# A change to a kernel

A Trainium2 kernel in Tile for eight cores. Each change is traced through the code before it is run; then its result is given, and at the end why.

## The inputs

From the reference program:

~~~python
D_MODEL = 1024
BATCH = 1
SEQ = 1024
DEPTH = 1
DEC_BATCH = 1
DEC_SEQ = 512
PAST_LEN = 128
ATTN_WIDTH = D_MODEL // 2
CONV_WIDTH = D_MODEL - ATTN_WIDTH
HEAD_DIM = 64
N_HEADS = ATTN_WIDTH // HEAD_DIM
N_KV_HEADS = 2
KV_GROUP = N_HEADS // N_KV_HEADS
KV_WIDTH = N_KV_HEADS * HEAD_DIM
IN_WIDTH = ATTN_WIDTH + 2 * KV_WIDTH + 2 * CONV_WIDTH
CONV_K = 31
GRID_W = 64
ROPE_THETA = 10000.0
AXIS_DIM = HEAD_DIM // 2
Q_BLOCK = 128
N_EXPERTS = 16
EXPERT_FF = 2 * D_MODEL
CAPACITY_FACTOR = 2
EPS = 1e-6
kernel_name = "hymba_attn_conformer_ec_moe_encoder"
_drawn_inputs = setup_float32
def setup_float32(seed: int = 0) -> dict:
    key = jax.random.key(0)
    ks = jax.random.split(key, 20)
    f32 = jnp.float32
    def nrm(k, shape, scale):
        return jax.random.normal(k, shape, f32) * scale
    def gain(k, shape):
        return 1.0 + 0.02 * jax.random.normal(k, shape, f32)
    return {
        "x_prompt": nrm(ks[0], (BATCH, SEQ, D_MODEL), 1.0),
        "x_sample": nrm(ks[1], (DEC_BATCH, DEC_SEQ, D_MODEL), 1.0),
        "attn_norm_g": gain(ks[2], (DEPTH, D_MODEL)),
        "w_in": nrm(ks[3], (DEPTH, D_MODEL, IN_WIDTH), D_MODEL ** -0.5),
        "q_norm_g": gain(ks[4], (DEPTH, HEAD_DIM)),
        "k_norm_g": gain(ks[5], (DEPTH, HEAD_DIM)),
        "conv_dw_w": nrm(ks[6], (DEPTH, CONV_K, CONV_WIDTH), CONV_K ** -0.5),
        "conv_dw_b": nrm(ks[7], (DEPTH, CONV_WIDTH), 0.02),
        "conv_ln_g": gain(ks[8], (DEPTH, CONV_WIDTH)),
        "conv_ln_b": nrm(ks[9], (DEPTH, CONV_WIDTH), 0.02),
        "attn_out_g": gain(ks[10], (DEPTH, ATTN_WIDTH)),
        "conv_out_g": gain(ks[11], (DEPTH, CONV_WIDTH)),
        "w_out": nrm(ks[12], (DEPTH, D_MODEL, D_MODEL), D_MODEL ** -0.5),
        "ffn_norm_g": gain(ks[13], (DEPTH, D_MODEL)),
        "w_router": nrm(ks[14], (DEPTH, D_MODEL, N_EXPERTS), D_MODEL ** -0.5),
        "w_gate": nrm(ks[15], (DEPTH, N_EXPERTS, D_MODEL, EXPERT_FF), D_MODEL ** -0.5),
        "w_up": nrm(ks[16], (DEPTH, N_EXPERTS, D_MODEL, EXPERT_FF), D_MODEL ** -0.5),
        "w_down": nrm(ks[17], (DEPTH, N_EXPERTS, EXPERT_FF, D_MODEL), EXPERT_FF ** -0.5),
    }
def setup_float32(seed=0):
    import zlib
    import numpy as np
    out = dict(_drawn_inputs(seed))
    spreads = {}
    factors = {'q_norm_g': 4.269,
     'k_norm_g': 3.853,
     'conv_ln_g': 4.043,
     'conv_ln_b': 4.695,
     'attn_out_g': 4.389,
     'conv_out_g': 4.23,
     'ffn_norm_g': 4.272}
    for name, (base, spread) in spreads.items():
        noise = np.random.default_rng([zlib.crc32(name.encode()), seed]).standard_normal(out[name].shape)
        drawn = base * np.exp(spread * noise) if base else spread * noise
        out[name] = __import__('jax').numpy.asarray(drawn.astype(out[name].dtype))
    for name, factor in factors.items():
        out[name] = (out[name] * factor).astype(out[name].dtype)
    return out
def setup_inputs():
    return {k: jnp.asarray(v).astype(jnp.bfloat16) for k, v in setup_float32(0).items()}
~~~

## The kernel

This version passes the check below. Parts that the changes do not touch are left out, as marked.

~~~python
import contextlib
import numpy as np
import concourse.bass as bass
import concourse.tile as tile
from concourse import mybir
F32 = mybir.dt.float32
BF = mybir.dt.bfloat16
FP = mybir.dt.float16
ACT = mybir.ActivationFunctionType
ALU = mybir.AluOpType
AX = mybir.AxisListType
ET = mybir.EngineType
GRP = [list(range(8))]
EPS = 1e-6
ALL8 = ("core_a", "core_b", "hbm")
KB = 1024
def input_shard_spec():
    return {
        "w_gate": (None, ALL8, None, None),
        "w_up": (None, ALL8, None, None),
        "w_down": (None, ALL8, None, None),
    }
def _rope_table():
    n = 1024
    row = np.repeat(np.arange(n // 64, dtype=np.float64), 64)
    col = np.tile(np.arange(64, dtype=np.float64), n // 64)
    inv = 10000.0 ** (-np.arange(0, 32, 2, dtype=np.float64) / 32)
    ang = np.concatenate([row[:, None] * inv, col[:, None] * inv], axis=-1)
    c, s = np.cos(ang), np.sin(ang)
    t = np.zeros((n, 128), np.float32)
# ... lines 31 to 35 left out
def _tables():
    p = np.arange(128)
    eye = np.eye(128, dtype=np.float32)
    iota = np.tile(p.astype(np.float32), (128, 1))
    i32 = (p[:, None] % 32 == np.arange(32)[None, :]).astype(np.float32)
    sel = np.zeros((128, 4, 8), np.float32)
    for j in range(4):
        for t in range(8):
            sel[4 * t + j, j, t] = 1.0
    c16 = np.concatenate([eye, iota, i32, sel.reshape(128, 32), p[:, None] + 128.0 * np.arange(8), np.tile(128.0 * (7 - np.arange(8)), (128, 1))], axis=1).astype(np.float16)
    tri = np.where(p[None, :] > p[:, None], 1e-37, 0.0).astype(np.float32)
    pair = (p[:, None] % 64 == p[None, :] % 64).astype(np.float32)
    c32 = np.concatenate([eye, tri, pair, np.ones((128, 128), np.float32)], axis=1)
    pc = np.zeros((8, 128, 8 + 256), np.float32)
    rope = _rope_table()
    for c in range(8):
# ... lines 52 to 64 left out
        pc[c, 64:128, 136:264] = rope[c * 64:(c + 1) * 64]
    return c16, c32, pc, np.arange(1024, dtype=np.float16)[None]
def kernel(tc, ins, outs):
    nc = tc.nc
# ... lines 69 to 76 left out
    with contextlib.ExitStack() as st:
        RG = st.enter_context(tc.tile_pool(name="RG", bufs=1))
        cst = st.enter_context(tc.tile_pool(name="cst", bufs=1))
        f2 = st.enter_context(tc.tile_pool(name="f2", bufs=8))
        sm = st.enter_context(tc.tile_pool(name="sm", bufs=4))
        ps = st.enter_context(tc.tile_pool(name="ps", bufs=8, space=bass.MemoryType.PSUM))
        dr = st.enter_context(tc.tile_pool(name="dr", bufs=1, space=bass.MemoryType.DRAM))
        st.enter_context(tc.manual_schedule(engines={ET.PE, ET.SP}))
        def R(shape, dt, name, kb):
            return RG.tile(shape, dt, name=name, offset=int(kb * KB))
        def T2(shape, dt, name):
            return f2.tile(shape, dt, name=name, tag="f2")
        def PS(shape, dt, name):
            return ps.tile(shape, dt, name=name, tag="b")
        def S(shape, name, dt=F32):
            n = int(np.prod(shape[1:])) * mybir.dt.size(dt)
            tag = 32 if n <= 32 else 64 if n <= 64 else 1024 if n > 512 else 512
            return sm.tile(shape, dt, name=name, tag=f"s{tag}", bufs=(24 if tag == 32 else 4))
        def rsq(out, ss, scale, eps, cols):
            t = S([128, cols], "rsq_t")
            p0 = out.start_partition()
            p = out.shape[0]
            tv = t[p0:p0 + p]
            pool.tensor_scalar(tv, ss, scale, eps, op0=ALU.mult, op1=ALU.add)
            pool.tensor_tensor(out, tv, nhalf[p0:p0 + p, 0:cols], op=ALU.pow)
# ... lines 102 to 106 left out
        c16 = cst.tile([128, 336], FP, name="c16")
        act.dma_start(out=c16[:], in_=c16_t[:, :])
        gx = cst.tile([128, 8], BF, name="gx")
        act.dma_start(out=gx[:], in_=ins["attn_norm_g"][0, :].rearrange("(k p) -> p k", p=128), allow_slow_non_contiguous=True)
        qkg = cst.tile([128, 2, 64], BF, name="qkg")
# ... lines 112 to 115 left out
        pcs = cst.tile([128, 264], F32, name="pcs")
# ... lines 117 to 127 left out
        c32 = cst.tile([128, 512], F32, name="c32")
# ... lines 129 to 137 left out
        dwb = cst.tile([128, 4], BF, name="dwb")
# ... lines 139 to 144 left out
        wr = cst.tile([128, 8, 16], BF, name="wr")
        sp.dma_start(out=wr[:], in_=ins["w_router"][0].rearrange("(k p) e -> p k e", p=128))
        wo = R([128, 8, 1024], BF, "wo", 124)
        def load_wo(k, n):
            sp.dma_start(out=wo[:, k:k + n], in_=ins["w_out"][0].rearrange("(k p) c -> p k c", p=128)[:, k:k + n])
        io = cst.tile([128, 1024], FP, name="io")
# ... lines 151 to 156 left out
        nhalf = cst.tile([128, 8], F32, name="nhalf")
        pool.memset(nhalf[:], -0.5)
        ones = cst.tile([128, 1], FP, name="ones")
        pool.memset(ones[:], 1.0)
        wch = {}
        ORDER = [(k, c) for c in range(4) for k in "gu"] + [("d", c) for c in range(4)]
        def load_chunk(e, i):
            kind, c = ORDER[i]
            t = R([128, 4096], BF, f"w{kind}{e}{c}", 8 * i)
            if kind == "d":
                v = t[:].rearrange("p (k c) -> p k c", k=16)
                src = ins["w_down"][0, e].rearrange("(k p) c -> p k c", p=128)[:, :, c * 256:(c + 1) * 256]
            else:
                v = t[:].rearrange("p (k c) -> p k c", k=8)
                w = ins["w_gate"] if kind == "g" else ins["w_up"]
                src = w[0, e].rearrange("(k p) c -> p k c", p=128)[:, :, c * 512:(c + 1) * 512]
            sp.dma_start(out=v, in_=src)
            wch[(e, kind, c)] = v
        identb = cst.tile([128, 128], BF, name="identb")
        dve.tensor_copy(identb[:], ident)
        gxf = cst.tile([128, 8], F32, name="gxf")
        dve.tensor_copy(gxf[:], gx[:])
        xT = R([128, 8, 2, 256], FP, "xT", 140)
        xn_ss = cst.tile([128, 4], F32, name="xn_ss")
        xn_rs = cst.tile([128, 4], F32, name="xn_rs")
        pts = [PS([128, 4, 256], BF, "pt") for _ in range(2)]
        def x_split(ti, xt):
            for k in range(8):
                pe.transpose(pts[k // 4][:, k % 4, ti * 128:(ti + 1) * 128], xt[:, k * 128:(k + 1) * 128], identb[:])
            for k in range(8):
                p = pts[k // 4][:, k % 4, ti * 128:(ti + 1) * 128]
                o = xT[:, k, :, ti * 128:(ti + 1) * 128]
                act.activation(o[:, 0, :], p, ACT.Copy, scale=gxf[:, k:k + 1])
                dve.scalar_tensor_tensor(o[:, 1, :], p, gxf[:, k:k + 1], o[:, 0, :], op0=ALU.mult, op1=ALU.subtract)
        ms = cst.tile([128, 4], F32, name="ms")
        eq = cst.tile([128, 2, 4], F32, name="eq")
        def x_norm(i, xt):
            junk = T2([128, 1024], BF, "junk")
            act.activation(junk[:], xt[:], ACT.Square, accum_out=xn_ss[:, i:i + 1])
            pool.tensor_scalar(ms[:, i:i + 1], xn_ss[:, i:i + 1], 1.0 / 1024, EPS, op0=ALU.mult, op1=ALU.add)
            pool.tensor_tensor(xn_rs[:, i:i + 1], ms[:, i:i + 1], nhalf[:, 0:1], op=ALU.pow)
            if i != 1:
                dve.tensor_scalar(eq[:, 0, i:i + 1], ms[:, i:i + 1], 64 * EPS, None, op0=ALU.mult)
                dve.tensor_scalar(eq[:, 1, i:i + 1], ms[:, i:i + 1], EPS, None, op0=ALU.mult)
        x_norm(0, x0)
        x_split(0, x0)
        rt = []
        for s in range(2):
            rp = ropes[s]
            t = cst.tile([128, 2, 2, 64], F32, name=f"rt{s}")
# ... lines 207 to 215 left out
        def rope(src, rows, nh, j, s, out, rs):
            T = rows.stop - rows.start
            raw = T2([128, nh * 64], F32, "raw")
            act.copy(raw[rows], src)
            r3 = raw[rows].rearrange("p (h d) -> p h d", d=64)
            t1 = T2([128, nh, 64], F32, "t1")
            dve.tensor_tensor(t1[rows], src.rearrange("p (h d) -> p h d", d=64),
                              rt[s][rows, j, 0, :].unsqueeze(1).to_broadcast([T, nh, 64]), op=ALU.mult)
            t2 = T2([128, nh, 64], F32, "t2")
            v2 = t2[rows].rearrange("p h (d two) -> p h d two", two=2)
            s2 = r3.rearrange("p h (d two) -> p h d two", two=2)
            b2 = rt[s][rows, j, 1, :].rearrange("p (d two) -> p d two", two=2)
            for o, eng in ((0, pool if nh > 2 else dve), (1, dve)):
                eng.tensor_tensor(v2[:, :, :, o], s2[:, :, :, 1 - o],
                                  b2[:, :, o].unsqueeze(1).to_broadcast([T, nh, 32]), op=ALU.mult)
            dve.tensor_tensor(t1[rows], t1[rows], t2[rows], op=ALU.add)
            dve.tensor_tensor(out, t1[rows], rs.unsqueeze(2).to_broadcast([T, nh, 64]), op=ALU.mult)
        KA, KB_, VA, qA, qB = [None] * 2, [None] * 2, [None] * 2, [None] * 2, [None] * 2
        AT = 76
        KA[0] = R([128, 2, 8, 128], FP, "KA0", AT)
# ... lines 236 to 242 left out
        qA[1] = cst.tile([128, 2, 4, 64], FP, name="qA1")
# ... lines 244 to 254 left out
        def k_side(s, src_k, src_v, vrows, T, rsi):
# ... lines 256 to 269 left out
            vs = cst.tile([128, 2, 129], FP, name=f"vs{s}")
# ... lines 271 to 274 left out
        def k_transpose(s, kh, kl, T):
            pka = PS([128, 2, T], FP, "pka")
            pkb = PS([64, 2, T], FP, "pkb")
            for h in range(2):
                pe.transpose(pka[:, h, :], kh[0:T, h, :, :].rearrange("p a d -> p (a d)"), ident[:T, :T])
            for h in range(2):
                pe.transpose(pkb[:, h, :], kl[0:T, h, :], ident[:T, :T])
            ka = R([128, 2, T], FP, f"ksa{s}", 152 + 0.5 * s)
            kb = R([64, 2, T], FP, f"ksb{s}", 153 + 0.5 * s)
            dve.tensor_copy(ka[:], pka[:])
            act.copy(kb[:], pkb[:])
            return ka, kb
        CW = ((0, 160, 128), (160, 96, 64))
        conv_pc = {}
        def conv_proj(s, c):
            lo, w, _ = CW[s]
            pc = PS([128, 2, 256], F32, "pc")
            for j, wt in enumerate((wcv, wcg)):
                n = 0
                for hl in range(2):
                    for k in range(8):
                        pe.matmul(pc[:, j, 0:w], lhsT=wt[:, k, c * 128:(c + 1) * 128], rhs=xT[:, k, hl, lo:lo + w],
                                  start=n == 0, stop=n == 15)
                        n += 1
            conv_pc[s, c] = pc
        Uhl = [R([128, 4, 2, 160], FP, "Uhl0", 148), R([128, 4, 2, 96], FP, "Uhl1", 150.5)]
        ud = [dr.tile([512, 320], FP, name="ud0"), dr.tile([512, 192], FP, name="ud1")]
        USH = [R([128, 16, 316], FP, "USH0", 52), R([128, 16, 188], FP, "USH1", 52 + 10112 / 1024)]
        def glu(s, c):
# ... lines 304 to 312 left out
            dve.scalar_tensor_tensor(u[:], th[:], 1.0, cr[:], op0=ALU.add, op1=ALU.mult)
            for o, i, n in (((16, 0, 144), (0, 144, 16)) if s == 0 else ((0, 0, 96),)):
                act.copy(Uhl[s][:, c, 0, o:o + n], u[:, i:i + n])
                (dve if s == 0 else pool).tensor_tensor(Uhl[s][:, c, 1, o:o + n], u[:, i:i + n], Uhl[s][:, c, 0, o:o + n], op=ALU.subtract)
            sp.dma_start(out=ud[s][c * 128:(c + 1) * 128], in_=Uhl[s][:, c].rearrange("p a t -> p (a t)"))
        def shift(s, c):
            n = 2 * CW[s][1] - 4
            src = ud[s][c * 128:(c + 1) * 128].rearrange("(g c) x -> c g x", c=32)
            for j in range(4):
                sp.dma_start(out=USH[s][32 * j:32 * j + 32, 4 * c:4 * c + 4, :], in_=src[:, :, j + 1:j + 1 + n])
        khP, klP, vsP = k_side(0, pkP[:, 0:128], pkP[:, 128:256], slice(0, 128), 128, 0)
        pqP = PS([128, 512], F32, "pq")
# ... lines 325 to 331 left out
        Rb = cst.tile([128, 256], F32, name="Rb")
# ... lines 333 to 335 left out
        for ti in range(2):
            D = S([128, 128], "D")
            dve.tensor_scalar(D[:], identf, xn_rs[:, 0:1] if ti == 0 else rsm[:], None, op0=ALU.mult)
            pe.matmul(pR[:, ti * 128:(ti + 1) * 128], lhsT=onesf, rhs=D[:], start=True, stop=True)
        dve.tensor_copy(Rb[:], pR[:])
        kaP, kbP = k_transpose(0, khP, klP, 128)
        with tc.collective(replica_groups=GRP, shared_outs=[KA[0][:], KB_[0][0:64], VA[0][:]], sems=2, stream="kp") as cc:
            r1, r2 = cc.sems
            i1 = cc.remote_dma_broadcast_einops(KA[0][:], kaP[:], remote_sem=r1, repeat="R p h t -> S p h R t")
            i2 = cc.remote_dma_broadcast_einops(KB_[0][0:64], kbP[:], remote_sem=r1, repeat="R p h t -> S p h R t")
            i3 = cc.remote_dma_broadcast_einops(VA[0][:].rearrange("p r h d -> p r (h d)"), vsP[:].rearrange("p h d -> p (h d)"),
                                                remote_sem=r2, repeat="R p f -> S p R f")
            cc.wait_inc(r1, i1 + i2, acquire=[KA[0][:], KB_[0][0:64]])
            cc.wait_inc(r2, i3, acquire=[VA[0][:]])
        def q_side(s, src, nh, rsi):
            sq = T2([128, nh * 64], F32, "sq")
            act.activation(sq[:], src, ACT.Square)
            ss = S([128, 8], "qss")
            dve.tensor_reduce(ss[:, 0:nh], sq[:].rearrange("p (h d) -> p h d", d=64), axis=AX.X, op=ALU.add)
            rs = S([128, 8], "qrs")
            rsq(rs[:, 0:nh], ss[:, 0:nh], 1.0, eq[:, 0, rsi:rsi + 1], nh)
            qf = T2([128, nh, 64], F32, "qf")
            rope(src, slice(0, 128), nh, 0, s, qf[:], rs[:, 0:nh])
            qh = T2([128, nh, 2, 64], FP, "qh")
            if s == 0:
                parts = ((slice(0, 128), slice(0, 4), 0), (slice(0, 128), slice(4, 8), 1))
            else:
                parts = ((slice(0, 64), slice(0, 4), 0), (slice(64, 128), slice(0, 4), 1))
            for rows, hs, hi in parts:
# ... lines 365 to 385 left out
        dwp = cst.tile([128, 16, 8], F32, name="dwp")
# ... lines 387 to 390 left out
        mx = cst.tile([128, 2, 8], F32, name="mx")
        dwbf = cst.tile([128, 4], F32, name="dwbf")
        dve.tensor_copy(dwbf[:], dwb[:])
        CV = [R([128, 4, 128], F32, "CV0", 120), R([128, 4, 64], F32, "CV1", 122)]
        def pass1(i):
            for b in range(2):
                for g in range(2):
                    h = g * 4 + i
                    pm = PS([128, 512], F32, "pm")
                    rows = slice(64 * g, 64 * g + 64)
                    pe.matmul(pm[:], lhsT=qA[0][rows, h, :], rhs=Kf[0][rows, g, b * 512:(b + 1) * 512], start=True, stop=True)
                    dve.reduce_max(mx[:, b, h:h + 1], pm[:], axis=AX.X)
# ... lines 403 to 430 left out
        for tg in range(8):
            (dve if tg == 5 else pool).tensor_tensor(Wd[:, tg], dwp[:, :, tg].unsqueeze(2).to_broadcast([128, 16, 32]),
                               i32.unsqueeze(1).to_broadcast([128, 16, 32]), op=ALU.mult)
        pass1(1)
        Vd = dr.tile([512, 258], FP, name="Vd")
        def kq_s():
            kaS, kbS = k_transpose(1, khS, klS, 64)
            with tc.collective(replica_groups=GRP, shared_outs=[KA[1][:], KB_[1][0:64], Vd[:]], sems=2, stream="ks") as cc:
                r1, r2 = cc.sems
                i1 = cc.remote_dma_broadcast_einops(KA[1][:], kaS[:], remote_sem=r1, repeat="R p h t -> S p h R t")
                i2 = cc.remote_dma_broadcast_einops(KB_[1][0:64], kbS[:], remote_sem=r1, repeat="R p h t -> S p h R t")
                i3 = cc.remote_dma_broadcast_einops(Vd[:], vsS[64:128].rearrange("p h d -> p (h d)"),
                                                    remote_sem=r2, repeat="R p f -> S (R p) f")
                cc.wait_inc(r1, i1 + i2, acquire=[KA[1][:], KB_[1][0:64]])
                cc.wait_inc(r2, i3, acquire=[Vd[:]])
        def q_s():
            pqb = PS([128, 4, 2, 64], FP, "pqb")
            for h in range(4):
                pe.transpose(pqb[:, h].rearrange("p g t -> p (g t)"), qhS[:, h].rearrange("p a d -> p (a d)"), ident)
            dve.tensor_copy(qA[1][:], pqb[:].rearrange("p i g t -> p g i t"))
            act.copy(qB[1][0:64, 0], pqb[0:64, :, 0, :])
            act.copy(qB[1][0:64, 1], pqb[64:128, :, 1, :])
# ... lines 453 to 495 left out
        PT = [R([128, 8, 512], FP, f"PT{g}", 100 + 8 * g) for g in range(2)]
# ... lines 497 to 499 left out
        def max_rows(g):
            pn = PS([128, 128], FP, "pn")
            pe.transpose(pn[64:68, :], nm[:, g * 4:(g + 1) * 4], ident, tile_position=(0, 64))
            dve.tensor_tensor(qB[0][64:68, g * 4:(g + 1) * 4, :], pn[64:68, :].unsqueeze(1).to_broadcast([4, 4, 128]),
                              pcs[64:68, 1:5].unsqueeze(2).to_broadcast([4, 4, 128]), op=ALU.mult)
        def scores(g, r):
            p = PS([128, 512], F32, "pst")
            pe.matmul(p[:], lhsT=Kf[0][:, g, r * 128:(r + 1) * 128],
                      rhs=qA[0][:, g * 4:(g + 1) * 4, :].rearrange("p h t -> p (h t)"), start=True, stop=False)
            pe.matmul(p[:], lhsT=Lf[0][0:68, g, r * 128:(r + 1) * 128],
                      rhs=qB[0][0:68, g * 4:(g + 1) * 4, :].rearrange("p h t -> p (h t)"), start=False, stop=True)
            act.activation(PT[g][:, r, :], p[:], ACT.Exp)
        pov = [None, None]
        def pv(g, r):
            if r == 0:
                pov[g] = PS([128, 4, 65], F32, "pov")
            for h in range(4):
                for hl in range(2):
                    w = 65 if hl == 0 else 64
                    pe.matmul(pov[g][:, h, 0:w], lhsT=PT[g][:, r, h * 128:(h + 1) * 128],
                              rhs=VA[0][:, r, g, 65 * hl:65 * hl + w],
                              start=(r == 0 and h == 0 and hl == 0), stop=(r == 7 and h == 3 and hl == 1), skip_group_check=True)
        at = [T2([128, 512], F32, "at") for _ in range(2)]
        def att_out(g):
            rc = S([128, 4], "rc")
            dve.reciprocal(rc[:], pov[g][:, :, 64])
            dve.tensor_tensor(at[0][:, g * 256:(g + 1) * 256].rearrange("p (h d) -> p h d", d=64),
                              pov[g][:, :, 0:64], rc[:].unsqueeze(2).to_broadcast([128, 4, 64]), op=ALU.mult)
        mxs = cst.tile([128, 2, 2], FP, name="mxs")
        def pass1_s():
            for ip in range(2):
                for g in range(2):
                    pm = PS([128, 512], F32, "pm")
                    rows = slice(64 * g, 64 * g + 64)
                    pe.matmul(pm[:], lhsT=qA[1][rows, g, 2 * ip:2 * ip + 2, :].rearrange("p i t -> p (i t)"),
                              rhs=Kf[1][rows, g, :], start=True, stop=True)
                    dve.reduce_max(mxs[:, g, ip:ip + 1], pm[:], axis=AX.X)
        def max_rows_s(g):
            pn = PS([128, 128], FP, "pn")
            pe.transpose(pn[64:66, :], mxs[:, g, :], ident, tile_position=(0, 64))
            dve.tensor_tensor(qB[1][64:66, g].rearrange("p (a b) t -> p a (b t)", a=2), pn[64:66, :].unsqueeze(1).to_broadcast([2, 2, 128]),
                              pcs[64:66, 5:7].unsqueeze(2).to_broadcast([2, 2, 128]), op=ALU.mult)
        def scores_s(g, r):
            p = PS([128, 256], F32, "pst")
            pe.matmul(p[:], lhsT=Kf[1][:, g, r * 128:(r + 1) * 128], rhs=qA[1][:, g].rearrange("p i t -> p (i t)"),
                      start=True, stop=False)
            pe.matmul(p[:], lhsT=Lf[1][0:66, g, r * 128:(r + 1) * 128], rhs=qB[1][0:66, g].rearrange("p i t -> p (i t)"),
                      start=False, stop=True)
            act.activation(PTs[:, r, g, :], p[:], ACT.Exp)
        povs = [None, None]
        def pv_s(g):
            povs[g] = PS([128, 2, 65], F32, "pov")
            n = 0
            for r in range(4):
                for ip in range(2):
                    for hl in range(2):
                        w = 65 if hl == 0 else 64
                        pe.matmul(povs[g][:, ip, 0:w], lhsT=PTs[:, r, g, ip * 128:(ip + 1) * 128],
                                  rhs=VA[1][:, r, g, 65 * hl:65 * hl + w], start=n == 0, stop=n == 15, skip_group_check=True)
# ... lines 559 to 565 left out
        def conv_post(s):
            T = 128 if s == 0 else 64
# ... lines 568 to 575 left out
            rsq(rl[:T], mv[:T, 1:2], 1.0, EPS, 1)
            yield
            z = T2([128, 512], F32, "z")
            dve.scalar_tensor_tensor(z[:T], pcv[:T], mv[:T, 0:1], gb[:T, 2, :], op0=ALU.subtract, op1=ALU.mult)
            dve.scalar_tensor_tensor(z[:T], z[:T], rl[:T], gb[:T, 3, :], op0=ALU.mult, op1=ALU.add)
            tz = T2([128, 512], F32, "tz")
            act.activation(tz[:T], z[:T], ACT.Tanh, scale=0.5)
            yield
            dve.scalar_tensor_tensor(z[:T], tz[:T], 1.0, z[:T], op0=ALU.add, op1=ALU.mult)
            cz[s] = z
            yield
        cz, hlv = {}, {}
        def split_norm(s, v, gi, eps):
            T = 128 if s == 0 else 64
# ... lines 590 to 593 left out
            rsq(rs[:T], ss[:T], 1.0 / 512, eps, 1)
            yield
            dve.scalar_tensor_tensor(v[:T], v[:T], rs[:T], gb[:T, gi, :], op0=ALU.mult, op1=ALU.mult)
            o = T2([128, 2, 512], FP, "hl")
            act.copy(o[:T, 0], v[:T])
            dve.tensor_tensor(o[:T, 1], v[:T], o[:T, 0], op=ALU.subtract)
            hlv[s, gi] = o
            yield
        mT = [R([128, 16, 128], FP, "mT0", 96), R([128, 16, 64], FP, "mT1", 152)]
        def mix_T(s, o, j):
            T = 128 if s == 0 else 64
            pa = PS([128, 8, T], FP, "pa")
            for hl in range(2):
                for k in range(4):
                    pe.transpose(pa[:, hl * 4 + k, :], o[:T, hl, k * 128:(k + 1) * 128], ident[:T, :T])
            (act.copy if j == 0 or s == 1 else dve.tensor_copy)(mT[s][:, 8 * j:8 * j + 8, :], pa[:])
        rowd = [dr.tile([3, 8, 128], F32, name="rd0"), dr.tile([3, 8, 64], F32, name="rd1")]
        hd = [dr.tile([1024, 1024], FP, name="hd0"), dr.tile([512, 1024], FP, name="hd1")]
        def step(g, n=1):
            for _ in range(n):
                next(g, None)
        def drain(g):
            for _ in g:
                pass
        rl, rsc = {}, {}
        SQ = ((1024, 128, 8), (512, 64, 4))
        def rank_load(e, s):
            n, cap, nt = SQ[s]
            col = S([128, 8], "col")
            flat = rowd[s][e].rearrange("r t -> (r t)")
            sp.dma_start(out=col[:, 0:nt], in_=flat.rearrange("(j p) -> p j", p=128), allow_slow_non_contiguous=True)
            row = R([128, n], F32, f"row{e}{s}", 100 + 4 * e if s == 0 else 116 + 2 * e)
            sp.dma_start(out=row[:], in_=flat.partition_broadcast(128))
            if e == 0:
                rsc[s] = S([128, 8], "rsc")
                sp.dma_start(out=rsc[s][:, 0:nt], in_=rowd[s][2].rearrange("r t -> (r t)").rearrange("(j p) -> p j", p=128),
                             allow_slow_non_contiguous=True)
            return row, col
        def router(s):
            T = 128 if s == 0 else 64
            x1 = X1[s]
            W = 1024 if s == 0 else 512
            pf = T2([128, 512], F32, "pf")
            hh = [T2([128, 2, 512], FP, "hh") for _ in range(W // 512)]
            ss = S([128, 2], "ss2")
            hT = [T2([128, 8, T], FP, "hT") for _ in range(2)]
            nb = W // 512
            pfs = [pf] + [T2([128, 512], F32, "pf") for _ in range(nb - 1)]
            share = tc.collective(replica_groups=GRP, shared_outs=[hd[s][:]], sems=1, stream=f"h{s}")
            cc = share.__enter__()
            inc = 0
            for b in range(nb):
                if s == 0:
                    dve.tensor_tensor(pfs[b][:], x1[:, b * 512:(b + 1) * 512], gff[:, b * 512:(b + 1) * 512], op=ALU.mult)
                else:
                    for v in range(2):
                        rows = slice(64 * v, 64 * v + 64)
                        dve.tensor_tensor(pfs[b][rows], x1[rows], gff[rows, v * 512:(v + 1) * 512], op=ALU.mult)
                act.copy(hh[b][:, 0], pfs[b][:])
            for b in range(nb):
                dve.tensor_tensor(hh[b][:, 1], pfs[b][:], hh[b][:, 0], op=ALU.subtract)
                for v in ((b,) if s == 0 else (0, 1)):
                    src = hh[b][:, 0, :] if s == 0 else hh[0][64 * v:64 * v + 64, 0, :]
                    inc += cc.remote_dma_broadcast_einops(hd[s][:, v * 512:(v + 1) * 512], src, remote_sem=cc.sems[0],
                                                          repeat="R p f -> S (R p) f")
            cc.wait_inc(cc.sems[0], inc, acquire=[hd[s][:]])
            share.__exit__(None, None, None)
            for hl in range(2):
                ph = PS([128, 8, T], FP, "ph")
                if s == 0:
                    for k in range(8):
                        pe.transpose(ph[:, k, :], hh[k // 4][:, hl, (k % 4) * 128:(k % 4 + 1) * 128], ident)
                    (act.copy if hl == 0 else dve.tensor_copy)(hT[hl][:], ph[:])
                else:
                    for k in range(4):
                        pe.transpose(ph[:, 2 * k:2 * k + 2, :].rearrange("p a t -> p (a t)"), hh[0][:, hl, k * 128:(k + 1) * 128], ident)
                    (act.copy if hl == 0 else dve.tensor_copy)(
                        hT[hl][:].rearrange("p (a k) t -> p a k t", a=2), ph[:].rearrange("p (k a) t -> p a k t", a=2))
            junk = T2([128, 1024], BF, "junk")
            act.activation(junk[:, 0:W], x1[:], ACT.Square, accum_out=ss[:, 0:1])
            if s == 1:
                pp = PS([128, 1], F32, "pp")
                pe.matmul(pp[:], lhsT=pair, rhs=ss[:, 0:1], start=True, stop=True)
                dve.tensor_copy(ss[:, 1:2], pp[:])
            rs = S([128, 1], "rs")
            rsq(rs[:], ss[:, (0 if s == 0 else 1):(1 if s == 0 else 2)], 1.0 / 1024, EPS, 1)
            yield
            pl = PS([128, 16], F32, "pl")
            n = 0
            for hl in range(2):
                for k in range(8):
                    pe.matmul(pl[:T], lhsT=hT[hl][:, k, :], rhs=wr[:, k, :], start=n == 0, stop=n == 15)
                    n += 1
            lm = S([128, 1], "lm")
            dve.reduce_max(lm[:T], pl[:T], axis=AX.X)
            nb_ = S([128, 1], "nb")
            dve.scalar_tensor_tensor(nb_[:T], lm[:T], -1.0, rs[:T], op0=ALU.mult, op1=ALU.mult)
            ex = S([128, 16], "ex")
            se = S([128, 1], "se")
            act.activation(ex[:T], pl[:T], ACT.Exp, bias=nb_[:T], scale=rs[:T], accum_out=se[:T])
            dve.reciprocal(se[:T], se[:T])
            af = S([128, 24], "af")
            a3 = af[:T].rearrange("p (s a) -> p s a", a=3)
            dve.tensor_scalar(a3[:, :, 0:2], ex[:T].rearrange("p (s a) -> p s a", a=2), se[:T], None, op0=ALU.mult)
            pool.tensor_copy(a3[:, :, 2:3], rs[:T].unsqueeze(1).to_broadcast([T, 8, 1]))
            yield
            paf = PS([24, T], F32, "paf")
            pe.transpose(paf[:], af[:T], identf[:T, :T])
            aT = S([24, 128], "aT")
            dve.tensor_copy(aT[:, 0:T], paf[:])
            with tc.collective(replica_groups=GRP, shared_outs=[rowd[s][:]], sems=1, stream=f"aff{s}") as cc:
                (r,) = cc.sems
                inc = cc.remote_dma_broadcast_einops(rowd[s][:], aT[:, 0:T], remote_sem=r, rearrange="R (S a) t -> S a R t")
                cc.wait_inc(r, inc, acquire=[rowd[s][:]])
            yield
            for e in range(2):
                rl[e, s] = rank_load(e, s)
                yield
        L = cst.tile([128, 6], F32, name="L")
        LA = cst.tile([128, 8, 6], F32, name="LA")
        xg = [[R([128, 8, 128], FP, "xgP0", 96), R([128, 8, 64], FP, "xgS0", 146)],
              [R([128, 8, 128], FP, "xgP1", 98), R([128, 8, 64], FP, "xgS1", 147)]]
        ac = [R([128, 16, 128], BF, "acP", 140), R([128, 16, 64], BF, "acS", 144)]
        xrs = {}
        mk = dr.tile([64, 8], FP, name="mk")
        def rank(e, s, rc):
            n, cap, nt = SQ[s]
            row, col = rc
            tg = S([128, 8, 3], "tg", FP)
            dve.tensor_copy(tg[:, 0:nt, 0], tokid[:, 0:nt])
            prk = PS([128, 8], F32, "prk")
            wins = S([128, 8], "wins")
            for i in range(nt):
                C = T2([128, n], FP, "C")
                dve.scalar_tensor_tensor(C[:, i * 128:(i + 1) * 128], row[:, i * 128:(i + 1) * 128], col[:, i:i + 1], tri,
                                         op0=ALU.subtract, op1=ALU.is_lt)
                if i < nt - 1:
                    dve.tensor_scalar(C[:, (i + 1) * 128:n], row[:, (i + 1) * 128:n], col[:, i:i + 1], None, op0=ALU.is_le)
                    junk = T2([128, n], FP, "junk")
                    act.activation(junk[:, (i + 1) * 128:n], C[:, (i + 1) * 128:n], ACT.Copy, accum_out=wins[:, i:i + 1])
                for j in range(i, nt):
                    pe.matmul(prk[:, j:j + 1], lhsT=C[:, j * 128:(j + 1) * 128], rhs=ones[:],
                              start=(i == 0 and j == 0), stop=(i == nt - 1 and j == nt - 1), skip_group_check=True)
                yield
            rk = S([128, 8], "rk")
            dve.tensor_tensor(rk[:, 0:nt - 1], later[:, 8 - nt:7], wins[:, 0:nt - 1], op=ALU.subtract)
            dve.tensor_tensor(rk[:, 0:nt - 1], rk[:, 0:nt - 1], prk[:, 0:nt - 1], op=ALU.add)
            dve.tensor_copy(rk[:, nt - 1:nt], prk[:, nt - 1:nt])
            dve.tensor_copy(tg[:, 0:nt, 1], col[:, 0:nt])
            dve.tensor_copy(tg[:, 0:nt, 2], rsc[s][:, 0:nt])
            OH = T2([128, nt, cap], FP, "OH")
            for j in range(nt):
                dve.tensor_scalar(OH[:, j, :], iota[:, 0:cap], rk[:, j:j + 1], None, op0=ALU.is_equal)
            yield
            pi = PS([128, 2, 3], F32, "pi")
            for j in range(nt):
                pe.matmul(pi[0:cap, 0, :], lhsT=OH[:, j, :], rhs=tg[:, j, :], start=j == 0, stop=j == nt - 1)
            ix = S([128, 1], "ix", mybir.dt.uint32)
            dve.tensor_copy(ix[0:cap], pi[0:cap, 0, 0:1])
            rsl = S([128, 1], "rsl")
            dve.tensor_copy(rsl[0:cap], pi[0:cap, 0, 2:3])
            dg = S([128, 128], "dg", FP)
            dve.tensor_scalar(dg[0:cap, 0:cap], ident[0:cap, 0:cap], rsl[0:cap], None, op0=ALU.mult)
            if s == 0:
                dve.tensor_copy(L[:, 2 * e:2 * e + 2], pi[:, 0, 0:2])
            else:
                rows = slice(64 * e, 64 * e + 64)
                for j in range(nt):
                    pe.matmul(pi[rows, 1, :], lhsT=OH[:, j, :], rhs=tg[:, j, :], start=j == 0, stop=j == nt - 1,
                              skip_group_check=True)
                dve.tensor_copy(L[rows, 4:6], pi[rows, 1, 0:2])
            xr = T2([128, 1024], FP, "xr")
            pool.indirect_dma_start(out=xr[0:cap, :], out_offset=None, in_=hd[s][:],
                                    in_offset=bass.IndirectOffsetOnAxis(ap=ix[0:cap, 0:1], axis=0))
            xrs[e, s] = xr
            yield
            for b in range(2):
                px = PS([128, 4, cap], F32, "px")
                for k in range(4):
                    pe.matmul(px[:, k, :], lhsT=xr[0:cap, (4 * b + k) * 128:(4 * b + k + 1) * 128], rhs=dg[0:cap, 0:cap],
                              start=True, stop=True)
                (act.copy if b == 0 else dve.tensor_copy)(xg[e][s][:, 4 * b:4 * b + 4], px[:])
            yield
        def gate_up(e, s, hook=lambda m: None):
            cap = SQ[s][1]
            per = 256 // cap
            for m0 in range(0, 16, per):
                pab = PS([128, 2, per, cap], F32, "pab")
                for i in range(per):
                    m = m0 + i
                    for j, kd in enumerate("gu"):
                        w = wch[(e, kd, m // 4)]
                        for k in range(8):
                            pe.matmul(pab[:, j, i, :], lhsT=w[:, k, (m % 4) * 128:(m % 4 + 1) * 128], rhs=xg[e][s][:, k, :],
                                      start=(j == 0 and i == 0 and k == 0), stop=(j == 1 and i == per - 1 and k == 7),
                                      skip_group_check=True)
                    hook(m)
                sl = S([128, per, cap], "sl")
                act.activation(sl[:], pab[:, 0], ACT.Silu)
                dve.tensor_tensor(ac[s][:, m0:m0 + per, :], sl[:], pab[:, 1], op=ALU.mult)
        Rp = [R([128, 2, 8, 64], BF, f"Rp{e}", 148 + 2 * e) for e in range(2)]
        Rs = R([128, 2, 8, 64], BF, "Rs", 158)
        def down_p(e, hook=lambda m: None):
            Op = T2([128, 2, 8, 64], BF, "Op")
            for a in range(2):
                py = PS([128, 512], F32, "py")
                for q in range(2):
                    for k in range(16):
                        pe.matmul(py[:, q * 256:(q + 1) * 256], lhsT=ac[0][:, k, :], rhs=wch[(e, "d", 2 * a + q)][:, k, :],
                                  start=(q == 0 and k == 0), stop=(q == 1 and k == 15), skip_group_check=True)
                    hook(2 * a + q)
                f = py[:].rearrange("p (s f) -> p s f", s=8)
                act.copy(Op[:, a, 0:4], f[:, 0:4])
                dve.tensor_copy(Op[:, a, 4:8], f[:, 4:8])
                with tc.collective(replica_groups=GRP, shared_outs=[Rp[e][:, a]], sems=1, stream="down") as cc:
                    (r,) = cc.sems
                    i1 = cc.remote_dma_broadcast_einops(Rp[e][:, a], Op[:, a], remote_sem=r, rearrange="R p S f -> S p R f")
                    cc.wait_inc(r, i1, acquire=[Rp[e][:, a]])
                yield
        def down_s(e, hook=lambda a: None):
            rs_ = Rs[64 * e:64 * e + 64]
            for a in range(2):
                Os = T2([64, 8, 64], BF, "Os")
                py = PS([128, 256], F32, "pys")
                for k in range(16):
                    for v in range(2):
                        pe.matmul(py[64 * v:64 * v + 64, :], lhsT=ac[1][:, k, :], rhs=wch[(e, "d", 2 * a + v)][:, k, :],
                                  start=k == 0, stop=k == 15)
                hook(a)
                act.copy(Os[:, 0:4], py[0:64, :].rearrange("p (s f) -> p s f", s=4))
                dve.tensor_copy(Os[:, 4:8], py[64:128, :].rearrange("p (s f) -> p s f", s=4))
                with tc.collective(replica_groups=GRP, shared_outs=[rs_[:, a]], sems=1, stream="down") as cc:
                    (r,) = cc.sems
                    inc = cc.remote_dma_broadcast_einops(rs_[:, a], Os[:], remote_sem=r, rearrange="R p S f -> S p R f")
                    cc.wait_inc(r, inc, acquire=[rs_[:, a]])
        X1 = [R([128, 1024], F32, "X1p", 112), R([128, 512], F32, "X1s", 152)]
        pmP, pmS = [None, None], []
        def out_mm_p(hh, kk, wk, first, last):
            if first:
                pmP[hh] = PS([128, 512], F32, "pmP")
            for hl in range(2):
                for k in range(4):
                    pe.matmul(pmP[hh][:], lhsT=mT[0][:, kk + hl * 4 + k, :], rhs=wo[:, wk + k, hh * 512:(hh + 1) * 512],
                              start=(first and hl == 0 and k == 0), stop=(last and hl == 1 and k == 3))
        def out_mm_s(kk, wk, first, last):
            if first:
                pmS.append(PS([128, 512], F32, "pmS"))
            for hl in range(2):
                for k in range(4):
                    for v in range(2):
                        pe.matmul(pmS[0][64 * v:64 * v + 64, :], lhsT=mT[1][:, kk + hl * 4 + k, :],
                                  rhs=wo[:, wk + k, v * 512:(v + 1) * 512], start=(first and hl == 0 and k == 0),
                                  stop=(last and hl == 1 and k == 3))
        conv(0, 3)
        max_rows(0)
        pass1_s()
        for r in range(3):
            scores(0, r)
        conv(1, 0)
        conv(1, 1)
        max_rows_s(0)
# ... lines 855 to 862 left out
        cp1 = conv_post(1)
        step(cp1)
        for r in range(3, 6):
            scores(0, r)
        step(cp1)
        pv_s(0)
        pv_s(1)
        sao1 = split_norm(1, at[1], 0, EPS)
        step(sao1)
        cp0 = conv_post(0)
        step(cp0)
        step(cp1)
        sco1 = split_norm(1, cz[1], 1, 4 * EPS)
        step(sco1)
        for r in range(6, 8):
            scores(0, r)
        step(sao1)
        step(cp0)
        for i in range(7, 9):
            load_chunk(0, i)
        for r in range(4):
            pv(0, r)
        mix_T(1, hlv[1, 0], 0)
        step(sco1)
        for r in range(2):
            scores(1, r)
        out_mm_s(0, 0, True, False)
        step(cp0)
        mix_T(1, hlv[1, 1], 1)
        for r in range(2, 4):
# ... lines 893 to 901 left out
        sco0 = split_norm(0, cz[0], 1, 4 * EPS)
        step(sco0)
        for r in range(4):
            pv(1, r)
        next(r1)
        for r in range(6, 8):
            scores(1, r)
        step(sco0)
        next(r1)
        for r in range(4, 8):
            pv(1, r)
        att_out(1)
        sao0 = split_norm(0, at[0], 0, EPS)
        step(sao0)
        mix_T(0, hlv[0, 1], 1)
        next(r1)
        st.enter_context(tc.manual_schedule(engines={ET.Pool}))
        step(sao0)
        out_mm_p(0, 8, 4, True, False)
        next(r1)
        mix_T(0, hlv[0, 0], 0)
        out_mm_p(1, 8, 4, True, False)
        load_chunk(0, 9)
        add = lambda hh: dve.tensor_tensor(X1[0][:, hh * 512:(hh + 1) * 512], pmP[hh][:], xrP[:, hh * 512:(hh + 1) * 512], op=ALU.add)
        out_mm_p(0, 0, 0, False, True)
        out_mm_p(1, 0, 0, False, True)
        with tc.manual_schedule(engines={ET.DVE}):
            add(0)
            rank01 = rank(0, 1, rl[0, 1])
            step(rank01, 4)
            add(1)
            r0 = router(0)
            next(r0)
            next(r0)
            step(rank01)
            next(r0)
            step(rank01)
        next(r0)
        load_chunk(0, 10)
        load_chunk(0, 11)
        drain(r0)
        drain(r1)
        step(rank01)
        rank00 = rank(0, 0, rl[0, 0])
        r10 = rank(1, 0, rl[1, 0])
        r11 = rank(1, 1, rl[1, 1])
        def bg0(m):
            if 4 <= m < 13 or m == 15:
                step(rank00)
        gate_up(0, 1, bg0)
        down_s(0, lambda a: step(r10, 2))
        drain(rank00)
        XDp = R([128, 8, 2, 64], F32, "XDp", 154)
        xd1 = dr.tile([512, 2, 64], F32, name="xd1")
        with tc.collective(replica_groups=GRP, shared_outs=[XDp[:], xd1[:]], sems=1, stream="res") as cc:
            (r,) = cc.sems
            inc = 0
            for a in range(2):
                inc += cc.remote_dma_broadcast_einops(XDp[:, :, a, :], X1[0][:, a * 512:(a + 1) * 512].rearrange("p (s f) -> p s f", s=8),
                                                      remote_sem=r, rearrange="R p S f -> S p R f")
                inc += cc.remote_dma_broadcast_einops(xd1[:, a, :], X1[1][64 * a:64 * a + 64].rearrange("p (s f) -> p s f", s=8),
                                                      remote_sem=r, rearrange="R p S f -> S (R p) f")
            cc.wait_inc(r, inc, acquire=[XDp[:], xd1[:]])
        def bg(m):
            if m < 6:
                step(r10)
            elif m < 12:
                step(r11)
        with tc.manual_schedule(engines={ET.DVE}):
            gate_up(0, 0, bg)
        for i in range(8):
            load_chunk(1, i)
        with tc.collective(replica_groups=GRP, shared_outs=[LA[:]], sems=1, stream="lists") as cc:
            (r,) = cc.sems
            inc = cc.remote_dma_broadcast_einops(LA[:], L[:], remote_sem=r, repeat="R p f -> S p R f")
            cc.wait_inc(r, inc, acquire=[LA[:]])
        drain(down_p(0))
        drain(r10)
        drain(r11)
        for i in range(8, 12):
            load_chunk(1, i)
        Gp = [R([128, 8, 1024], FP, "Gp0", 100), R([128, 8, 1024], FP, "Gp1", 124)]
        Gs = R([128, 8, 512], FP, "Gs", 116)
        accP = [PS([128, 4, 2, 64], F32, f"acc{i}") for i in range(2)]
        accS = PS([128, 4, 2, 64], F32, "accS")
        def gmat(G, n, c, r):
            dve.tensor_scalar(G[:, r, :], io[:, 0:n], LA[:, r, c:c + 1], LA[:, r, c + 1:c + 2], op0=ALU.is_equal, op1=ALU.mult)
        def combine_p(e, halves):
            for b in range(2):
                for t in range(4):
                    lo = (b * 4 + t) * 128
                    for r in range(8):
                        pe.matmul(accP[b][:, t, halves], lhsT=Gp[e][:, r, lo:lo + 128], rhs=Rp[e][:, halves, r, :],
                                  start=(e == 0 and t == 0 and r == 0), stop=(e == 1 and t == 3 and r == 7), skip_group_check=True)
        def combine_s(a):
            for t in range(4):
                for r in range(8):
                    pe.matmul(accS[:, t, a], lhsT=Gs[:, r, t * 128:(t + 1) * 128], rhs=Rs[:, a, r, :],
                              start=(a == 0 and t == 0 and r == 0), stop=(a == 1 and t == 3 and r == 7), skip_group_check=True)
        ya = [R([128, 8, 8, 64], BF, "ya0", 100), R([128, 8, 8, 64], BF, "ya1", 108)]
        yas = [R([128, 4, 8, 64], BF, "yas0", 0), R([128, 4, 8, 64], BF, "yas1", 4)]
        def out_p(a):
            yb = T2([128, 8, 64], BF, "yb")
            for b in range(2):
                dve.tensor_tensor(yb[:, 4 * b:4 * b + 4], accP[b][:, :, a, :], XDp[:, 4 * b:4 * b + 4, a, :], op=ALU.add)
            with tc.collective(replica_groups=GRP, shared_outs=[ya[a][:]], sems=1, stream=f"out{a}") as cc:
                (r,) = cc.sems
                inc = cc.remote_dma_broadcast_einops(ya[a][:], yb[:], remote_sem=r, repeat="R p t f -> S p t R f")
                cc.wait_inc(r, inc, acquire=[ya[a][:]])
            sp.dma_start(out=outs[0][0].rearrange("(t p) c -> p t c", p=128)[:, :, a * 512:(a + 1) * 512],
                         in_=ya[a][:].rearrange("p t r f -> p t (r f)"))
        def out_s(a):
            ys = T2([128, 4, 64], BF, "ys")
            dve.tensor_tensor(ys[:], accS[:, :, a, :], xds[:, :, a, :], op=ALU.add)
            with tc.collective(replica_groups=GRP, shared_outs=[yas[a][:]], sems=1, stream=f"outs{a}") as cc:
                (r,) = cc.sems
                inc = cc.remote_dma_broadcast_einops(yas[a][:], ys[:], remote_sem=r, repeat="R p t f -> S p t R f")
                cc.wait_inc(r, inc, acquire=[yas[a][:]])
            sp.dma_start(out=outs[1][0].rearrange("(t p) c -> p t c", p=128)[:, :, a * 512:(a + 1) * 512],
                         in_=yas[a][:].rearrange("p t r f -> p t (r f)"))
        xds = T2([128, 4, 2, 64], F32, "xds")
        sp.dma_start(out=xds[:], in_=xd1[:].rearrange("(t p) v f -> p t v f", p=128))
        def gm(m):
            if m < 8:
                gmat(Gp[0], 1024, 0, m)
            else:
                gmat(Gp[1], 1024, 2, m - 8)
                gmat(Gs, 512, 4, m - 8)
# ... lines 1030 to 1034 left out
        def half_b(m):
            if m == 7:
                combine_p(1, slice(1, 2))
                out_p(1)
        gate_up(1, 1, half_b)
        down_s(1)
        for a in range(2):
            combine_s(a)
            out_s(a)
~~~

## The check

Each version is built for the chip and then run in the instruction-level simulator with its race detector on. The run must end, and the outputs must be finite and agree with the reference within bounds. A version can fail by a data race, a semaphore race, a deadlock, NaN or inf, wrong values, a read of memory that it has not written, or a refusal by the build. The simulator fills memory that was never written with NaN and refuses most reads of bytes that still belong to an earlier tile. Tile gives a tile its slot at its first write; tiles of one tag take their slots in the order in which the code first writes them, while other ready work may be reordered; a deadlock over slots is found when the kernel is built.

## Change 1, to the kernel above

~~~diff
--- before.py
+++ after.py
@@ -639,9 +639,12 @@
             hT = [T2([128, 8, T], FP, "hT") for _ in range(2)]
             nb = W // 512
             pfs = [pf] + [T2([128, 512], F32, "pf") for _ in range(nb - 1)]
-            share = tc.collective(replica_groups=GRP, shared_outs=[hd[s][:]], sems=1, stream=f"h{s}")
-            cc = share.__enter__()
-            inc = 0
+            def share(v):
+                src = hh[v][:, 0, :] if s == 0 else hh[0][64 * v:64 * v + 64, 0, :]
+                dst = hd[s][:, v * 512:(v + 1) * 512]
+                with tc.collective(replica_groups=GRP, shared_outs=[dst], sems=1, stream=f"h{s}{v}") as cc:
+                    inc = cc.remote_dma_broadcast_einops(dst, src, remote_sem=cc.sems[0], repeat="R p f -> S (R p) f")
+                    cc.wait_inc(cc.sems[0], inc, acquire=[dst])
             for b in range(nb):
                 if s == 0:
                     dve.tensor_tensor(pfs[b][:], x1[:, b * 512:(b + 1) * 512], gff[:, b * 512:(b + 1) * 512], op=ALU.mult)
@@ -652,12 +655,10 @@
                 act.copy(hh[b][:, 0], pfs[b][:])
             for b in range(nb):
                 dve.tensor_tensor(hh[b][:, 1], pfs[b][:], hh[b][:, 0], op=ALU.subtract)
-                for v in ((b,) if s == 0 else (0, 1)):
-                    src = hh[b][:, 0, :] if s == 0 else hh[0][64 * v:64 * v + 64, 0, :]
-                    inc += cc.remote_dma_broadcast_einops(hd[s][:, v * 512:(v + 1) * 512], src, remote_sem=cc.sems[0],
-                                                          repeat="R p f -> S (R p) f")
-            cc.wait_inc(cc.sems[0], inc, acquire=[hd[s][:]])
-            share.__exit__(None, None, None)
+            for v in range(1 if s == 0 else 2):
+                share(v)
+            if s == 0:
+                yield
             for hl in range(2):
                 ph = PS([128, 8, T], FP, "ph")
                 if s == 0:
@@ -705,6 +706,8 @@
                 (r,) = cc.sems
                 inc = cc.remote_dma_broadcast_einops(rowd[s][:], aT[:, 0:T], remote_sem=r, rearrange="R (S a) t -> S a R t")
                 cc.wait_inc(r, inc, acquire=[rowd[s][:]])
+            if s == 0:
+                share(1)
             yield
             for e in range(2):
                 rl[e, s] = rank_load(e, s)
@@ -810,7 +813,7 @@
                     i1 = cc.remote_dma_broadcast_einops(Rp[e][:, a], Op[:, a], remote_sem=r, rearrange="R p S f -> S p R f")
                     cc.wait_inc(r, i1, acquire=[Rp[e][:, a]])
                 yield
-        def down_s(e, hook=lambda a: None):
+        def down_s(e, hook=lambda a, k: None):
             rs_ = Rs[64 * e:64 * e + 64]
             for a in range(2):
                 Os = T2([64, 8, 64], BF, "Os")
@@ -819,7 +822,7 @@
                     for v in range(2):
                         pe.matmul(py[64 * v:64 * v + 64, :], lhsT=ac[1][:, k, :], rhs=wch[(e, "d", 2 * a + v)][:, k, :],
                                   start=k == 0, stop=k == 15)
-                hook(a)
+                    hook(a, k)
                 act.copy(Os[:, 0:4], py[0:64, :].rearrange("p (s f) -> p s f", s=4))
                 dve.tensor_copy(Os[:, 4:8], py[64:128, :].rearrange("p (s f) -> p s f", s=4))
                 with tc.collective(replica_groups=GRP, shared_outs=[rs_[:, a]], sems=1, stream="down") as cc:
@@ -932,10 +935,11 @@
             add(1)
             r0 = router(0)
             next(r0)
+            step(rank01)
             next(r0)
             step(rank01)
             next(r0)
-            step(rank01)
+            next(r0)
         next(r0)
         load_chunk(0, 10)
         load_chunk(0, 11)
@@ -946,10 +950,15 @@
         r10 = rank(1, 0, rl[1, 0])
         r11 = rank(1, 1, rl[1, 1])
         def bg0(m):
-            if 4 <= m < 13 or m == 15:
+            if m >= 10:
                 step(rank00)
+        def bd0(a, k):
+            if a == 0 and k in (2, 4, 7, 12):
+                step(rank00)
+            elif a == 1 and k in (3, 6, 9, 12):
+                step(r10)
         gate_up(0, 1, bg0)
-        down_s(0, lambda a: step(r10, 2))
+        down_s(0, bd0)
         drain(rank00)
         XDp = R([128, 8, 2, 64], F32, "XDp", 154)
         xd1 = dr.tile([512, 2, 64], F32, name="xd1")
~~~

### Trace

1. The hunks in order.
   - (a) `router`: one collective over `hd[s][:]` on stream `h{s}` becomes `share(v)`, one per 512-column half, on stream `h{s}{v}` with one semaphore.
   - (b) For s=0 only `share(0)` runs early, followed by a new `yield`; for s=1 both halves run at once.
   - (c) `share(1)` for s=0 moves behind the `rowd` collective, so `hh[1]` (tag f2) lives longer.
   - (d) The `down_s` hook moves into the k loop as `hook(a, k)`, with a new default.
   - (e) The `rank01`/`r0` steps are reordered in the DVE block.
   - (f) `bg0` starts at m=10; `bd0` steps `rank00` and `r10`.

2. Operands of `share`. For s=0, v=0 the source is `hh[0][:, 0, :]`, shape [128,512] FP, and the destination is `hd[0][:, 0:512]`, with 8 ranks of 128 rows giving 1024 rows. For v=1 the source is `hh[1][:, 0, :]` and the columns are 512:1024. For s=1 the source is rows 64v..64v+63 of `hh[0]`, and 8 × 64 = 512 rows match `hd[1]`. Together the halves cover all that the old loop wrote. `hh[v][:, 0]` is written by `act.copy(hh[b][:, 0], pfs[b][:])` in the loop above. The name `cc` is bound inside `share`, and the later `cc` of `rowd` is separate. Shapes and names hold.

3. Semaphores. Could two increments meet one wait? Each half has its own collective, its own `cc.sems[0]` and its own stream name, and waits for exactly its own `inc`. Formerly one wait took the sum of two. The streams `h00`, `h01`, `h10` and `h11` each open once, so no generation repeats. For s=1 the two collectives may overlap in time, but each full count guards only its own columns. The Trainium skill's DMA page warns that two DMAs in flight on one semaphore can satisfy a wait early; separate semaphores avoid that.

4. Could a gather read `hd` before a half lands? The reader is `in_=hd[s][:]` in `rank`, over the whole tile. For s=1 both `share` calls sit before the first yield of `r1`, and `rank01` is built later. For s=0 `share(1)` is in the segment that ends at the yield after `rowd`. `rank00` and `r10` are created after `drain(r0)`, so both `acquire` lists come earlier in the program than every read of `hd[0]`. Their union is the full row, hence no unwritten column is gathered.

5. Count the yields of `r0`: after `share(0)` (1), after `rs` (2), after `a3` (3), after `rowd` and `share(1)` (4), `rank_load` e=0 (5), e=1 (6). Inside the DVE block four `next(r0)` run, reaching yield 4. The `next(r0)` after it gives `rank_load(0,0)`, and the drain gives e=1, so `rl[0,0]` and `rl[1,0]` exist when used. `r1` gets no new yield, since `if s == 0: yield`, so its `next` calls land as before.

6. Count `rank01`, nt=4: four loop yields from `step(rank01, 4)`, then step 5 builds `OH`, step 6 does `pi`, `ix` and the gather, and the last `step(rank01)` after `drain(r1)` does `px`. Three single steps remain in total. `px` still writes `xg[0][1]` before `gate_up(0, 1, bg0)`.

7. Does the longer life of `hh[1]` exhaust f2, with 8 slots? First writes in code order from `r0`: pf0, hh0, pf1, hh1, OH, hT0, hT1, junk, xr. Before `xr`, pf0 and pf1 are freed by the two subtractions into `hh[b][:, 1]`, which stand ahead on DVE. hh0 is freed by the transposes and `share(0)`. OH ends with the `pi` matmuls. hh1 itself waits only for `share(1)`, and no f2 tile is first written between `xr` and that call. The next are `rank00`'s `C` tiles, behind it. The preceding `C`/`junk` tiles of `rank01` need only PE matmuls and ACT copies already issued. No slot is held by work behind its own claimant.

8. Does the new order on PE, DVE and Pool form a cycle? DVE: `add(1)`, products and subtractions, `rk` and `OH`, the `hT[1]` copy, `ix`/`dg`/`L`, `nb`. PE: `prk`, the `ph` transposes, `pi`, `pl`, `paf`. `OH` needs `prk`, earlier on PE; `pi` needs `OH`, earlier on DVE; `pl` needs `hT`, ahead of `pi` on DVE. Pool: `rsq`, the gather, the `a3` copy. The gather needs `ix` and `hd[1]`, and `hd[1]` was sent in `r1`'s first segment by every core, ahead of this point. Thus nothing waits on later work.

9. Small tags. `dg` of `rank01` is 256 bytes (s512, 4 slots) and now precedes `af` (96 bytes) and `aT` (512 bytes): three live at most from these. `tg` (48 bytes) and `ex` (64 bytes) share s64, with two live. PSUM: `prk` is freed at step 5, before the two `ph` tiles, and `pi` is freed before `pl` is needed. These fit in 8 banks.

10. Now `rank00`, nt=8: `bg0` steps at m=10..15, six loop trips. `bd0` with a=0 gives k=2 and 4 (trips 6 and 7), k=7 (`OH`), k=12 (gather), ten in all. `drain(rank00)` does `px` before `gate_up(0, 0, bg)`. With a=1 `r10` gets four steps, equal to the former two times two, so the six steps in `bg` meet the same trips.

11. Is `py` damaged by foreign matmuls inside its accumulation? `prk` and `pi` are other tiles of tag b, each in its own bank. The Trainium skill's PSUM page says `first_mm` clears only the output's own bank over the quadrants written. `py` itself keeps start at k=0 for each 64-row half, in separate quadrants. The inserted matmuls wait on DVE work that does not need `py`, so PE proceeds.

12. Slots there: `xr` of `rank00` stays live until the drain, while `Os` and eight `C`/`junk` tiles of `r10` pass. Each `C` and `junk` is released by its own matmuls and ACT copy, and `Os` by its send. With `xr` and one `Os` held, six slots circulate. Does anything need `px` first? No; the matmuls of `r10` read only `C` and `ones`. PSUM holds `pys`, `prk` and `pi`, well within 8.

13. Callers of `down_s`: `down_s(0, bd0)` takes two arguments, and `down_s(1)` uses `lambda a, k: None`. `conv_post`, `split_norm` and the lines creating `r1` are partly left out and carry no changed call that is visible.

14. Weighing: no fault is found. The riskiest access is the late read of `hh[1]` by `share(1)` together with the whole-row gather of `hd[0]`. It is closed by the tile staying allocated until that read and by `cc.wait_inc(cc.sems[0], inc, acquire=[dst])` preceding `rank00`. The residual risk lies in how the builder treats half-tile DRAM destinations on two streams. The forecast is a pass.

Verdict before the run: it passes the check (chance of passing: 82 in 100).

### Result

The version passed the check.

## Why change 1 passed

A near version read memory that it had not written, or went out of bounds:

~~~text
concourse.bass_interp.WorkerFailure: Worker process crashed during simulation: 1 (exit code 1), 2 (exit code 1), 3 (exit code 1), 4 (exit code 1), 5 (exit code 1), 6 (exit code 1), 7 (exit code 1), 8 (exit code 1)
Worker 1 raised RuntimeError: Attempt to read data for sbuf tensor L_1304 (id: 161) accessed memory that's partially uninitialized
(The other workers' errors are in this exception's `raised`, and on stderr.)
~~~

From that version to this one:

~~~diff
--- before.py
+++ after.py
@@ -956,5 +956,5 @@
             if a == 0 and k in (2, 4, 7, 12):
                 step(rank00)
-            elif a == 1 and k in (5, 12):
+            elif a == 1 and k in (3, 6, 9, 12):
                 step(r10)
         gate_up(0, 1, bg0)
~~~

The weakest point is a step count. `L` is sent whole by `cc.remote_dma_broadcast_einops(LA[:], L[:], ...)`, and the code places that send before `drain(r10)`. Every column of `L` must therefore be written by generator steps taken earlier.

`r10` is `rank(1, 0, ...)` with nt=8: eight loop yields, a ninth after `OH`, and a tenth after the segment holding `dve.tensor_copy(L[:, 2 * e:2 * e + 2], pi[:, 0, 0:2])`, which writes columns 2:4. `bg` gives it six steps (`m < 6`), so `down_s(0, bd0)` must give at least four. `elif a == 1 and k in (3, 6, 9, 12)` does; the kernel before the change did it with `step(r10, 2)` in each of two `a` passes.

The near version's `k in (5, 12)` gave two, hence eight in all. Every loop trip ran, but `OH` and the copy into `L` fell to `drain(r10)`, after the send. That matches "sbuf tensor L_1304 ... partially uninitialized". The other columns were in place: `rank01` and `rank00` finish before, and `r11` (nt=4) reaches its `L` rows in the six steps for m=6 to 11.

The deciding rule comes from the code's order and the message: Tile orders a read only after writes the code has already issued. In the near version nothing in the code puts columns 2:4 in place before the send.

On a chip. No chip run of this version is shown, and a pass in the simulator leaves that open.

The trace in hindsight. The outcome was reached by counting, but not by the reason that mattered. Step 10 recounted `r10` correctly (four steps in `bd0`, six in `bg`) and settled it as equal to the earlier count. It never tied the ten steps to the copy into `L` that must precede the `lists` send, and step 14 named the late read of `hh[1]` with the `hd[0]` gather as the riskiest access instead.

The result settles step 14's doubt over half-tile DRAM destinations on two streams. The slot and bank reasoning of steps 7, 9 and 12 also stands under the build. Step 13 touched left-out lines without leaning on them.

To carry over. When a change re-spaces the steps of a generator across hooks, count the total steps taken before each read of what it produces, and check that the segment holding the write is reached before that read in code order, not merely before a later drain.
